# A change to a kernel

A Trainium2 kernel in raw Bass. Each change is traced through the code before it is run; then its result is given, and at the end why.

## The inputs

From the reference program:

~~~python
D_MODEL = 1024
BATCH = 1
SEQ = 256
DEPTH = 2
A_HEAD_DIM = 64
A_HEADS = D_MODEL // A_HEAD_DIM
DILATED_PAIRS = ((128, 1), (512, 4), (2048, 16))
DBLK = 128
MLA_HEADS = D_MODEL // 64
Q_RANK = 3 * D_MODEL // 8
KV_RANK = D_MODEL // 4
NOPE_DIM = 64
ROPE_DIM = 32
QK_DIM = NOPE_DIM + ROPE_DIM
V_DIM = 64
QBLK = 128
ROPE_THETA = 10000.0
N_EXPERTS = 64
N_GROUPS = 8
TOPK_GROUPS = 4
TOP_K = 6
EXPERT_DIM = D_MODEL // 4
SHARED_DIM = D_MODEL // 4
ROUTED_SCALE = 2.5
EXPERT_BLOCK = 256
NORM_EPS = 1e-6
kernel_name = 'yoco_dilated_mla_moe_adaln_block'
_drawn_inputs = setup_inputs
def setup_inputs(seed: int = 0) -> dict:
    key = jax.random.key(seed)
    ks = jax.random.split(key, 40)
    ctr = [0]
    def nxt():
        ctr[0] += 1
        return ks[ctr[0] - 1]
    f32 = jnp.float32
    D = D_MODEL
    n_a, n_b = _layer_split()
    def w(shape, fan_in, scale=1.0):
        return jax.random.normal(nxt(), shape, f32) * (scale * fan_in ** -0.5)
    def gain(shape):
        return 1.0 + 0.05 * jax.random.normal(nxt(), shape, f32)
    def small(shape, s):
        return s * jax.random.normal(nxt(), shape, f32)
    x = jax.random.normal(nxt(), (BATCH, SEQ, D), f32)
    c = jax.random.normal(nxt(), (BATCH, D), f32)
    pos = (jnp.arange(SEQ, dtype=jnp.int32)[None, :]
           + jax.random.randint(nxt(), (BATCH, 1), 0, 64, dtype=jnp.int32))
    return {
        'x': x, 'c': c, 'pos': pos,
        'ada_w': w((DEPTH, D, 6 * D), D, 0.5),
        'ada_b': small((DEPTH, 6 * D), 0.05),
        'norm1_g': gain((DEPTH, D)),
        'norm2_g': gain((DEPTH, D)),
        'a_w_qkv': w((n_a, D, 3 * A_HEADS * A_HEAD_DIM), D),
        'a_q_norm': gain((n_a, A_HEAD_DIM)),
        'a_k_norm': gain((n_a, A_HEAD_DIM)),
        'a_w_o': w((n_a, A_HEADS * A_HEAD_DIM, D), A_HEADS * A_HEAD_DIM),
        'kv_ada_w': w((D, 2 * D), D, 0.5),
        'kv_ada_b': small((2 * D,), 0.05),
        'kv_norm_g': gain((D,)),
        'kv_w_down': w((D, KV_RANK + ROPE_DIM), D),
        'kv_latent_norm': gain((KV_RANK,)),
        'kv_w_uk': w((KV_RANK, MLA_HEADS * NOPE_DIM), KV_RANK),
        'kv_w_uv': w((KV_RANK, MLA_HEADS * V_DIM), KV_RANK),
        'kv_k_norm': gain((QK_DIM,)),
        'b_w_dq': w((n_b, D, Q_RANK), D),
        'b_q_latent_norm': gain((n_b, Q_RANK)),
        'b_w_uq': w((n_b, Q_RANK, MLA_HEADS * QK_DIM), Q_RANK),
        'b_q_norm': gain((n_b, QK_DIM)),
        'b_w_o': w((n_b, MLA_HEADS * V_DIM, D), MLA_HEADS * V_DIM),
        'moe_w_router': w((DEPTH, D, N_EXPERTS), D),
        'moe_router_bias': small((DEPTH, N_EXPERTS), 0.01),
        'moe_w_gate_up': w((DEPTH, N_EXPERTS, D, 2 * EXPERT_DIM), D),
        'moe_w_down': w((DEPTH, N_EXPERTS, EXPERT_DIM, D), EXPERT_DIM),
        'moe_shared_gate_up': w((DEPTH, D, 2 * SHARED_DIM), D),
        'moe_shared_down': w((DEPTH, SHARED_DIM, D), SHARED_DIM),
    }
def setup_inputs(seed=0):
    import zlib
    import numpy as np
    out = dict(_drawn_inputs(seed))
    spreads = {}
    factors = {'kv_norm_g': 4.284,
     'kv_latent_norm': 3.358,
     'kv_k_norm': 5.584,
     'b_q_latent_norm': 4.97,
     'b_q_norm': 7.57}
    for name, (base, spread) in spreads.items():
        noise = np.random.default_rng([zlib.crc32(name.encode()), seed]).standard_normal(out[name].shape)
        drawn = base * np.exp(spread * noise) if base else spread * noise
        out[name] = __import__('jax').numpy.asarray(drawn.astype(out[name].dtype))
    for name, factor in factors.items():
        out[name] = (out[name] * factor).astype(out[name].dtype)
    return out
~~~

## The kernel

This version passes the check below. Parts that the changes do not touch are left out, as marked.

~~~python
import itertools
from contextlib import ExitStack
import numpy as np
import concourse.bass as bass
from concourse import mybir
P = 128
F32 = mybir.dt.float32
F32R = mybir.dt.float32r
I32 = mybir.dt.int32
ALU = mybir.AluOpType
ACT = mybir.ActivationFunctionType
AX_X = mybir.AxisListType.X
N = 256
NT = N // P
D = 1024
KT = D // P
H = 16
HD = 64
QR = 384
KVR = 256
ROPE = 32
QK = HD + ROPE
QW = 4 * QK
E = 64
# ... lines 25 to 27 left out
FE = 256
# ... lines 29 to 32 left out
ADA = 4 * 512
FIXED = 4
OVER = 32
# ... lines 36 to 38 left out
RING = 5
CH = 2048
SC = 3 * P
# ... lines 42 to 70 left out
def slots_in_turn(p):
    first = positions(p + 1)[0]
    turn = [4] + [(first + i) % 4 for i in range(4)]
    return [j % 4 if j < first else turn[(j - first) % 5] for j in range(E)]
GU_SLOT, DN_SLOT = slots_in_turn(SHARED_UP), slots_in_turn(SHARED_DOWN)
def earlier(slots, j):
# ... lines 77 to 88 stand in the diff
                  ("a_k_norm", 1), ("b_q_norm", 1), ("kv_k_norm", 1)):
    VR[_name] = (_at, _at + _n)
    _at += _n
NROWS = _at
NROWS_B = NROWS - P
def constants():
# ... lines 95 to 97 left out
    def put(name, value):
        c[:, CO[name][0]:CO[name][1]] = value
# ... lines 100 to 107 left out
    first = lambda e: E - 1 - e + 32768 * np.maximum(FIXED - e, 0)
    put("bonus_row", first(np.arange(E))[None, :])
    put("bonus_col", np.where(q < E, first(q), 0))
    put("rank_of", np.array(RANK_OF)[None, :])
    put("iota", np.arange(OVER)[None, :])
# ... lines 113 to 118 stand in the diff
def build(nc: bass.Bass, t: dict, out: bass.AP):
    with ExitStack() as ctx:
        sems = {}
        def sem(name):
            if name not in sems:
                sems[name] = ctx.enter_context(nc.semaphore(name))
            return sems[name]
        def sb(name, shape, dt=F32, scope=ctx):
            return scope.enter_context(nc.sbuf_tensor(name, shape, dt))
        bank = [ctx.enter_context(nc.psum_tensor(f"bank{i}", [P, 512], F32)) for i in range(8)]
        x = sb("x", [P, NT, D])
        xn = sb("xn", [P, NT, D])
        hT = sb("hT", [P, KT, N])
        gate = sb("gate", [P, 2, D])
        ring = sb("ring", [P, RING, CH])
# ... lines 134 to 136 left out
        qkv_w = w_gu_0 + [w_dn_both[:, :, :, :].rearrange("p u f d -> p (u f d)").rearrange("p (k n) -> p k n", k=KT)]
        w_router = sb("w_router", [P, 2, KT, E])
        cst = sb("cst", [P, NCONST])
        vcol = sb("vcol", [P, NROWS])
        bias_row = sb("bias_row", [P, 2, E])
        ropeg = sb("ropeg", [P, 2, ROPE])
        pos_q = sb("pos_q", [P, NT], I32)
        pos_qf = sb("pos_qf", [P, NT])
        csilu = sb("csilu", [P, KT])
        c_col = sb("c_col", [P, KT])
        mod = sb("mod", [P, 2 * 48 + 16])
        amp = sb("amp", [P, 5, KT])
# ... lines 149 to 151 left out
        def const(name, rows=P):
            return cst[0:rows, CO[name][0]:CO[name][1]]
        def col(name, i=0, n=1, rows=P):
            return vcol[0:rows, VR[name][0] + i:VR[name][0] + i + n]
        with ExitStack() as early:
            rows_a = sb("rows_a", [P, P], scope=early)
            rows_b = sb("rows_b", [P, P], scope=early)
            diag = sb("diag", [P, KT, P], scope=early)
            pos_k = sb("pos_k", [P, N], I32, scope=early)
            pos_kf = sb("pos_kf", [P, N], scope=early)
        with ExitStack() as att:
            qT = sb("qT", [P, H, N], scope=att)
            kT = sb("kT", [P, H, N], scope=att)
            v_sb = sb("v_sb", [P, NT, D], scope=att)
            negrel = sb("negrel", [P, SC], scope=att)
            smax = sb("smax", [P, H, NT], scope=att)
            nmax = sb("nmax", [P, H, NT], scope=att)
            lsum = sb("lsum", [P, H, NT], scope=att)
# ... lines 170 to 176 stand in the diff
                srs = sb("srs", [P, 8, 8], scope=first)
            with ExitStack() as heads:
# ... lines 179 to 181 left out
                acc = sb("acc", [P, ADA], scope=heads)
# ... lines 183 to 204 left out
        with ExitStack() as moe:
# ... lines 206 to 243 left out
            w_gu_1 = [sb(f"w_gu_1{u}", [P, KT, 2 * FE], scope=moe) for u in range(2)]
        junk = sb("junk", [P, D])
        def interleaved(h, j):
            return h[:, j // 2, :, :].rearrange("t k (c q) -> t c q k", c=KT)[:, 4 * (j % 2):4 * (j % 2) + 4, :, :]
# ... lines 248 to 254 stand in the diff
                if len(src.shape) == 2:
# ... lines 256 to 270 stand in the diff
        def by_rows(w):
            return w.rearrange("(k p) n -> p k n", p=P)
        def ada_chunks(g, k0, k1):
            for k in range(k0, k1):
                src, j = (t["ada_w"][g // 3], g % 3) if g < 6 else (t["kv_ada_w"], 0)
# ... lines 276 to 286 stand in the diff
                ada_chunks(4, 0, KT)
                kvd = by_rows(t["kv_w_down"])
# ... lines 289 to 301 left out
            sgu = by_rows(t["moe_shared_gate_up"][l])
            for j in range(2):
# ... lines 304 to 310 stand in the diff
            assert a + 1 < RING
            free = [r for r in range(RING) if r not in (a, a + 1)]
# ... lines 313 to 318 left out
        def slot(name):
# ... lines 320 to 325 stand in the diff
        def link(eng, ins):
            s = sem("chain_" + eng[0])
            eng[1] += 1
            ins.then_inc(s, 1)
            eng[2].wait_ge(s, eng[1])
        block = ctx.enter_context(nc.Block())
        @block.sync
        def _(sp):
            def load_chunks(names):
                for name in names:
                    i = number[name]
                    _, src, k, n = chunks[i]
# ... lines 338 to 343 stand in the diff
                    sp.wait_ge(sem(f"gu_done{l}"), 2 * PASS_OF[u] + 1 + half)
                elif GU_SLOT[j] == 4:
                    sp.wait_ge(sem("chunk_used"), number[("sgu", l, 1)] + 1)
                ks = slice(half * KT // 2, (half + 1) * KT // 2)
                sp.dma_start(gu_slot[l][GU_SLOT[j]][:, ks, :], gu_src[l](e)[:, ks, :])\
                  .then_inc(sem(f"gu_in{GU_SLOT[j]}{half}"), 16)
            def dn_load(l, j, e):
                u = earlier(DN_SLOT, j)
                if u is not None:
                    sp.wait_ge(sem(f"down_done{l}"), PASS_OF[u] + 1)
                elif DN_SLOT[j] == 2:
                    sp.wait_ge(sem("xT_ps"), 4 * (2 * l + 2))
                if DN_SLOT[j] == 4 and DN_SLOT.index(4) == j:
                    sp.wait_ge(sem("shared_done"), l + 1)
# ... lines 358 to 371 left out
            order = [c[0] for c in chunks]
            cut = [number[("sgu", 0, 1)] + 1, len(order)]
# ... lines 374 to 393 stand in the diff
                pass_loads(l, 1)
                sp.wait_ge(sem("order"), l + 1)
                for p in range(2, NP):
                    pass_loads(l, p)
                    if p == SHARED_DOWN:
                        sp.wait_ge(sem("chunk_used"), number[("sgu", l, 1)] + 1)
                        sp.dma_start(dn_slot[l][4][:, :, :], by_rows(t["moe_shared_down"][l])).then_inc(sem("sdn_in"), 16)
                sp.wait_ge(sem("table"), l + 1)
                sp.wait_ge(sem(f"gu_done{l}"), 2 * NP)
                sp.wait_ge(sem(f"down_done{l}"), NP)
                trips = sp.value_load(tab_i[0:1, ITEMS:ITEMS + 1], min_val=NP, max_val=NP + OVER // 2)
                with sp.If(trips > NP):
                    with sp.Fori(NP, trips) as p:
                        sp.wait_ge(sem(f"gu_done{l}"), 2 * p)
# ... lines 408 to 418 left out
            sp.wait_ge(sem("x_new"), 4)
            sp.dma_start(out.rearrange("b (t p) d -> p (b t) d", p=P), x[:, :, :]).then_inc(sem("stored"), 16)
            sp.wait_ge(sem("stored"), 16)
        @block.tensor
        def _(pe):
            def use(name):
                i = number[name]
                pe.wait_ge(sem(f"chunk_in{ring_of(i)}"), 16 * (i // RING + 1))
                return slot(name)
            def used(ins):
                ins.then_inc(sem("chunk_used"), 1)
            def mm(o, a, b, first, last):
# ... lines 431 to 437 stand in the diff
                        for ti in range(NT):
# ... lines 439 to 465 stand in the diff
                for g in range(2):
# ... lines 467 to 472 left out
            def attention(l, q_of, k_of):
# ... lines 474 to 497 left out
                for g in range(H // 2 + 3):
# ... lines 499 to 506 stand in the diff
                    if g == 8:
# ... lines 508 to 515 left out
                for c in range(4):
                    w = use(("wo", l, c))
                    for ti in range(NT):
                        for k in range(KT):
                            last = mm(bank[4 + c][:, ti * N:(ti + 1) * N], hT[:, k, ti * P:(ti + 1) * P], w[:, k, :],
# ... lines 521 to 526 stand in the diff
                                  k == 0, k == KT - 1)
# ... lines 528 to 544 left out
                mm(bank[4][:, E:2 * E], const("tri"), chosen[:, 1, :], False, True).then_inc(sem("ranks"), 1)
# ... lines 546 to 571 left out
                        pe.wait_ge(sem("order"), l + 1)
# ... lines 573 to 637 left out
                mm(bank[5][0:1, 128:128 + E], const("row")[0:E, :], hot[:, :], True, True).then_inc(sem("order_ps"), 1)
# ... lines 639 to 641 left out
                mm(bank[1][0:1, 132:133], flag[:, 3:4], const("ones")[0:E, 0:1], True, True).then_inc(sem("places"), 1)
# ... lines 643 to 658 left out
                mm(bank[1][0:1, 192:192 + OVER], const("row")[0:E, :], onehot[:, 4, :], True, True).then_inc(sem("over_ps"), 1)
# ... lines 660 to 684 left out
                with pe.If(trips > NP):
                    with pe.Fori(NP, trips) as p:
# ... lines 687 to 699 left out
                        for half in range(2):
                            for f in range(2):
                                for u in range(2):
                                    last = mm(bank[6 + half][u * C:(u + 1) * C, :], hhT[:, f, u * C:(u + 1) * C],
# ... lines 704 to 722 stand in the diff
                    pe.wait_ge(sem("qkT_sb"), c - 1)
# ... lines 724 to 748 stand in the diff
            attention(0, pair(qT), pair(kT))
# ... lines 750 to 754 left out
            for i, (name, b, n) in enumerate(((("kvd", 1, 0), 4, KVR), (("kvd", 1, 1), 5, ROPE), (("dq", 1, 0), 6, 256),
                                              (("dq", 1, 1), 7, QR - 256))):
                w = use(name)
                if b == 7:
                    pe.wait_ge(sem("mod_sb"), ADA_TURN[4] + 1)
# ... lines 760 to 817 left out
        def _(act):
            A = ["act", 0, act]
            def after(name):
                act.wait_ge(sem("chunk_used"), number[name] + 1)
            def copy(o, i, **kw):
# ... lines 823 to 832 stand in the diff
            def norm_root(n):
                if n == 0:
                    act.wait_ge(sem("x_in"), 16)
                    act.wait_ge(sem("const_in"), 16)
                else:
                    act.wait_ge(sem("x_new"), n)
                squares = junk[:, :] if n else hT[:, 0:D // N, :].rearrange("p k n -> p (k n)")
                for ti in range(NT):
                    link(A, nc.scalar.activation(squares, x[:, ti, :], ACT.Square, accum_out=small[:, ti:ti + 1]))
# ... lines 842 to 860 stand in the diff
                for g in range(2):
                    if l == 1 and g == 0:
                        act.wait_ge(sem("x_new"), 2)
                    for half in range(2):
# ... lines 865 to 872 stand in the diff
                for j in (1, 3):
                    act.wait_ge(sem("xT_ps"), 4 * n + j + 1)
                    for a, s0, dst in outs:
                        for kk in range(2):
                            k = 2 * j + kk
                            last = nc.scalar.activation(dst[:, k, :], bank[j][:, kk * N:(kk + 1) * N], ACT.Identity,
                                                        bias=mod[:, s0 + k:s0 + k + 1], scale=amp[:, a, k:k + 1])
                    last.then_inc(sem("hT_act"), 1)
# ... lines 881 to 887 stand in the diff
                    if g < H // 2:
# ... lines 889 to 906 left out
            def experts(l):
# ... lines 908 to 944 left out
                with act.If(trips > NP):
                    with act.Fori(NP, trips) as p:
                        act.wait_ge(sem(f"gath_done{l}"), p + 1)
                        for b, k in ((7, 4), (4, 0)):
                            last = copy(xg[l][0][:, k:k + 4, 0:P], bank[b][:, :].rearrange("p (k c) -> p k c", c=P))
# ... lines 950 to 971 stand in the diff
                        copy(qT[:, 2 * b:2 * b + 2, :].rearrange("p k n -> p (k n)"), src, scale=qk_gain[:, 0:1])\
# ... lines 973 to 978 stand in the diff
            act.wait_ge(sem("angles"), 1)
# ... lines 980 to 1039 left out
        def _(dve):
# ... lines 1041 to 1043 left out
                dve.wait_ge(sem("chunk_used"), number[name] + 1)
# ... lines 1045 to 1047 left out
            def modulation(g, a=None, s0=None, gain=None):
                bias = col("kv_ada_b", 0, 16) if g == 6 else col("ada_b", 16 * g, 16)
                dve.wait_ge(sem("ada_ps"), ADA_TURN[g] + 1)
                v.tensor_tensor(mod[:, 16 * g:16 * g + 16], bank[7][:, 0:16], bias, ALU.add).then_inc(sem("mod_sb"), 1)
                dve.wait_ge(sem("mod_sb"), ADA_TURN[g] + 1)
                if a is not None:
                    v.scalar_tensor_tensor(out=amp[:, a, :], in0=mod[:, s0:s0 + 8], scalar=1.0, in1=gain, op0=ALU.add,
                                           op1=ALU.mult).then_inc(sem("amp"), 1)
# ... lines 1056 to 1059 left out
                v.tensor_tensor(diag[:, :, :], const("ident").unsqueeze(1).broadcast_to([P, KT, P]),
                                mod[:, s0:s0 + 8].unsqueeze(2).broadcast_to([P, KT, P]), ALU.mult)\
                    .then_inc(sem("diag"), 1)
            def norm_scale(n):
                dve.wait_ge(sem("x_rt"), n + 1)
                link(V, v.reciprocal(small[:, 4:6], small[:, 2:4]))
                for ti in range(NT):
# ... lines 1067 to 1074 stand in the diff
                    for a, s0, dst in outs:
                        for kk in range(2):
                            k = 2 * j + kk
                            last = v.tensor_scalar(dst[:, k, :], bank[j][:, kk * N:(kk + 1) * N], amp[:, a, k:k + 1],
                                                   mod[:, s0 + k:s0 + k + 1], ALU.mult, ALU.add)
                    last.then_inc(sem("hT_dve"), 1)
# ... lines 1081 to 1087 stand in the diff
                    if g == 8 and l == 1:
                        modulation(5, 3, 80, col("norm2_g", 8, 8))
# ... lines 1090 to 1130 left out
            def experts(l):
# ... lines 1132 to 1198 left out
                v.scalar_tensor_tensor(out=keys[:, 0, :], in0=bank[5][0:E, 0:E], scalar=float(E), in1=const("bonus_row", E),
                                       op0=ALU.mult, op1=ALU.add)
# ... lines 1201 to 1205 left out
                v.tensor_scalar(hot[:, :], const("rank_of", E), rank[:, 0:1], None, ALU.is_equal)
# ... lines 1207 to 1222 left out
                v.tensor_copy(tab_i[:, 0:E], bank[5][0:1, 128:128 + E]).then_inc(sem("order"), 1)
# ... lines 1224 to 1228 left out
                    last = v.tensor_scalar(onehot[:, c, :], const("iota", E), place[:, c:c + 1], flag[:, c:c + 1],
                                           ALU.is_equal, ALU.mult)
# ... lines 1231 to 1305 left out
                ins.then_inc(sem("x_new"), 1)
# ... lines 1307 to 1329 stand in the diff
                    ins = v.tensor_scalar(acc[:, :], w, csilu[:, 0:1], None, ALU.mult)
                else:
                    ins = v.scalar_tensor_tensor(out=acc[:, :], in0=w, scalar=csilu[:, k:k + 1], in1=acc[:, :], op0=ALU.mult,
                                                 op1=ALU.add)
# ... lines 1334 to 1361 stand in the diff
            for ti in range(NT):
                link(V, v.tensor_scalar(ang[:, 0, ti, :], const("inv"), pos_qf[:, ti:ti + 1], None, ALU.mult))
# ... lines 1364 to 1371 left out
            v.tensor_scalar(a3, a3, -1.0, float(np.pi / 2), ALU.mult, ALU.add).then_inc(sem("angles"), 1)
# ... lines 1373 to 1456 left out
            nc.gpsimd.memset(rows_b[:, :], 0.0).then_inc(sem("rows_zero"), 1)
# ... lines 1458 to 1474 left out
~~~

## The check

Each version is built for the chip and then run in the instruction-level simulator with its race detector on. The run must end, and the outputs must be finite and agree with the reference within bounds. A version can fail by a data race, a semaphore race, a deadlock, NaN or inf, wrong values, a read of memory that it has not written, or a refusal by the build. The simulator fills memory that was never written with NaN and refuses most reads of bytes that still belong to an earlier tile.

## Change 1, to the kernel above

~~~diff
--- before.py
+++ after.py
@@ -77,12 +77,13 @@
     users = [i for i in range(j) if slots[i] == slots[j]]
     return users[-1] if users else None
 CO, _at = {}, 0
-for _name, _n in (("ident", P), ("tri", P), ("ones", P), ("logcount", SC), ("causal", SC), ("slot1", 96),
-                  ("iota", OVER), ("inv", ROPE // 2), ("quarters", 4), ("row", 1),
-                  ("bonus_row", E), ("bonus_col", 1), ("rank_of", E), ("eps", 1), ("halfpi", 1)):
+for _name, _n in (("ident", P), ("ones", P), ("quarters", 4), ("strips", 1), ("eps", 1), ("halfpi", 1),
+                  ("tri", P), ("logcount", SC), ("causal", SC), ("slot1", 96), ("iota", OVER), ("inv", ROPE // 2), ("row", 1),
+                  ("bonus_row", E), ("bonus_col", 1), ("rank_of", E)):
     CO[_name] = (_at, _at + _n)
     _at += _n
 NCONST = _at
+NCONST_A = CO["tri"][0]
 VR, _at = {}, 0
 for _name, _n in (("ada_b", 96), ("norm1_g", 16), ("norm2_g", 16), ("kv_ada_b", 16), ("kv_norm_g", 8),
                   ("b_q_latent_norm", 3), ("kv_latent_norm", 2), ("a_q_norm", 1),
@@ -113,6 +114,7 @@
     put("inv", np.power(np.float32(THETA), -np.arange(ROPE // 2, dtype=np.float32) / (ROPE // 2))[None, :])
     put("row", q)
     put("quarters", q == 32 * np.arange(4)[None, :])
+    put("strips", q % 32 == 0)
     put("eps", EPS)
     put("halfpi", np.pi / 2)
     return c
@@ -170,7 +172,7 @@
             rsum = sb("rsum", [P, H, NT], scope=att)
             ada_row = sb("ada_row", [P, 512], scope=att)
             with ExitStack() as first:
-                qkn = sb("qkn", [P, 3, NT * N], scope=first)
+                qkn = sb("qkn", [P, 4, NT * N], scope=first)
                 sq = sb("sq", [P, 2, NT * N], scope=first)
                 ssq = sb("ssq", [P, 8, 8], scope=first)
                 srt = sb("srt", [P, 8, 8], scope=first)
@@ -248,7 +250,7 @@
         def in_order(ps):
             return ps[:, :].rearrange("t (c q k) -> t c q k", c=4, k=KT)
         def rows_loads():
-            loads = []
+            loads_a, loads_b = [], []
             for name in ("ada_b", "norm1_g", "norm2_g", "kv_ada_b", "kv_norm_g", "b_q_latent_norm", "kv_latent_norm"):
                 r0, r1 = VR[name]
                 src = t[name]
@@ -256,15 +258,15 @@
                     src = src.rearrange("l (k p) -> (l k) p", p=P)
                 else:
                     src = src.rearrange("(k p) -> k p", p=P)
-                tile, off = (rows_a, 0) if r0 < P else (rows_b, P)
-                loads.append((tile[r0 - off:r1 - off, :], src))
+                tile, off, to = (rows_a, 0, loads_a) if r0 < P else (rows_b, P, loads_b)
+                to.append((tile[r0 - off:r1 - off, :], src))
             for name, n, reps in (("a_q_norm", HD, 2), ("a_k_norm", HD, 2), ("b_q_norm", QK, 1), ("kv_k_norm", QK, 1)):
                 src = t[name] if len(t[name].shape) == 2 else t[name].rearrange("(a n) -> a n", a=1)
                 r = VR[name][0] - P
                 for rep in range(reps):
-                    loads.append((rows_b[r:r + 1, rep * n:rep * n + n], src))
-            return loads
-        ROWS_IN = 16 * len(rows_loads())
+                    loads_b.append((rows_b[r:r + 1, rep * n:rep * n + n], src))
+            return loads_a, loads_b
+        ROWS_A, ROWS_B = rows_loads()
         chunks = []
         def chunk(name, src, k, n):
             chunks.append((name, src, k, n))
@@ -276,11 +278,14 @@
                 chunk(("ada", g, k), src.rearrange("(p k) n -> p k n", k=KT)[:, k:k + 1, j * ADA:(j + 1) * ADA], 1, ADA)
         ada_in_attention = (3, 5)
         def ada_by_pair(l, g):
-            k = {2: (0, 1), 3: (1, 3), 4: (3, 4), 5: (4, 6), 6: (6, 7), 7: (7, 8)}
+            k = ({4: (0, 2), 5: (2, 4), 6: (4, 6), 7: (6, 8)},
+                 {2: (0, 1), 3: (1, 3), 4: (3, 4), 5: (4, 6), 6: (6, 7), 7: (7, 8)})[l]
             return (ada_in_attention[l], *k[g]) if g in k else None
-        ADA_TURN = {0: 0, 1: 1, 2: 2, 6: 3, 3: 4, 4: 5, 5: 6}
-        AMP_TURN = {0: 1, 1: 2, 2: 4, 3: 5}
-        for g in (0, 1, 2, 6, 3):
+        ADA_TURN = {1: 4, 2: 5, 6: 6, 3: 7, 4: 8, 5: 9}
+        AMP_TURN = {1: 5, 2: 7, 3: 8}
+        SUMS_TURN = {1: 1, 2: 2, 6: 3}
+        BY_SUMS = {1: KT, 2: KT, 6: 4}
+        for g in (1, 2, 6, 3):
             ada_chunks(g, 0, KT)
         for l in range(2):
             if l == 1:
@@ -304,7 +309,7 @@
                 chunk(("sgu", l, j), sgu[:, :, j * 256:(j + 1) * 256], KT, 256)
         number = {c[0]: i for i, c in enumerate(chunks)}
         def ring_of(i):
-            return (i + 1) % RING
+            return (i + 4) % RING
         gu_slot, dn_slot, xg = [], [], []
         for l in range(2):
             a = ring_of(number[("sgu", l, 0)])
@@ -320,6 +325,15 @@
             i = number[name]
             _, _, k, n = chunks[i]
             return ring[:, ring_of(i), 0:k * n].rearrange("p (k n) -> p k n", k=k)
+        def ring_pair(r):
+            return ring[:, r:r + 2, :].rearrange("p a (k s n) -> p (a k) s n", s=2, n=N)
+        def as_block(w):
+            return w[:, :, :].rearrange("p a n -> p (a n)").rearrange("p (k s n) -> p k s n", s=2, n=N)
+        ada_0 = [ring_pair(0), ring_pair(2), as_block(w_gu_1[1]), as_block(kT)]
+        qkv_rows = [qkv_w[j // 2][:, :, :].rearrange("p k n -> p (k n)")[:, (j % 2) * CH:(j % 2 + 1) * CH]
+                    .rearrange("p (k n) -> p k n", k=2) for j in range(4)]
+        QKV_BANK = (0, 1, 2, 3, 6)
+        XT_BANK = (4, 5, 6, 4)
         GU_BANK = [2 if p == 1 else 5 for p in range(NP)]
         def loads(slots, l, j):
             return l * slots.count(slots[j]) + slots[:j + 1].count(slots[j])
@@ -338,6 +352,9 @@
                     if i >= RING:
                         sp.wait_ge(sem("chunk_used"), i - RING + 1)
                     sp.dma_start(slot(name), src).then_inc(sem(f"chunk_in{ring_of(i)}"), 16)
+            def qkv_piece(n):
+                sp.dma_start(qkv_w[n % 3][:, :, :], by_rows(t["a_w_qkv"][0])[:, :, n * 512:(n + 1) * 512])\
+                  .then_inc(sem(f"qkv_in{n}"), 16)
             def gu_load(l, j, e, half):
                 u = earlier(GU_SLOT, j)
                 if u is not None:
@@ -374,20 +391,50 @@
             done = 0
             for l in range(2):
                 if l == 0:
-                    load_chunks(order[0:8])
-                    for n in range(6):
-                        if n >= 3:
-                            sp.wait_ge(sem("qkv_ps"), 2 * (n - 3) + 2)
-                        sp.dma_start(qkv_w[n % 3][:, :, :], by_rows(t["a_w_qkv"][0])[:, :, n * 512:(n + 1) * 512])\
-                          .then_inc(sem(f"qkv_in{n % 3}"), 16)
-                        load_chunks(order[8 + 4 * n:12 + 4 * n])
-                    load_chunks(order[32:36])
+                    sp.dma_start(x[:, :, :], t["x"].rearrange("b (t p) d -> p (b t) d", p=P)).then_inc(sem("x_in"), 16)
+                    for j in range(4):
+                        by_p = t["ada_w"][0].rearrange("(p k) n -> p k n", k=KT)
+                        for s in range(2):
+                            sp.dma_start(ada_0[j][:, :, s, :], by_p[:, :, s * D + j * N:s * D + (j + 1) * N])\
+                              .then_inc(sem(f"ada_0_in{j}{s}"), 16)
+                        sp.dma_start(qkv_rows[j][:, :, :], by_rows(t["a_w_qkv"][0])[:, 2 * j:2 * j + 2, 0:D])\
+                          .then_inc(sem(f"qkv_rows_in{j}"), 16)
+                    sp.wait_ge(sem("rows_zero"), 1)
+                    for dst, src in ROWS_B:
+                        sp.dma_start(dst, src).then_inc(sem("rows_b_in"), 16)
+                    qkv_piece(2)
+                    sp.wait_ge(sem("qkv_rows_used"), 2)
+                    qkv_piece(3)
+                    sp.dma_start(cst[:, NCONST_A:NCONST], t["consts"][:, NCONST_A:NCONST]).then_inc(sem("mask_in"), 16)
+                    sp.dma_start(pos_k[:, :], t["pos"].broadcast_to([P, N])).then_inc(sem("mask_in"), 16)
+                    sp.dma_start(pos_q[:, :], t["pos"].rearrange("b (t p) -> p (b t)", p=P), allow_slow_non_contiguous=True)\
+                      .then_inc(sem("mask_in"), 16)
+                    load_chunks(order[0:1])
+                    sp.wait_ge(sem("ada_0_used"), 1)
+                    load_chunks(order[1:3])
+                    sp.wait_ge(sem("ada_0_used"), 2)
+                    load_chunks(order[3:5])
+                    sp.wait_ge(sem("qkv_ps"), 4)
+                    qkv_piece(4)
+                    load_chunks(order[5:9])
+                    sp.wait_ge(sem("qkv_ps"), 6)
+                    qkv_piece(5)
+                    done = number[("sgu", 0, 0)]
+                    load_chunks(order[9:done])
                     sp.wait_ge(sem("qkv_ps"), 12)
-                    done = 36
                 else:
                     load_chunks(order[done:number[("uq", 1, 0)]])
                     done = number[("uq", 1, 0)]
                 pass_loads(l, 0)
+                if l == 0:
+                    sp.dma_start(w_router[:, :, :, :].rearrange("p l k e -> p (l k) e"),
+                                 t["moe_w_router"].rearrange("l (k p) e -> p (l k) e", p=P)).then_inc(sem("router_in"), 16)
+                    for n in range(2):
+                        sp.dma_start(bias_row[:, n, :], t["moe_router_bias"][n:n + 1, :].broadcast_to([P, E]))\
+                          .then_inc(sem("router_in"), 16)
+                    sp.dma_start(ropeg[:, 0, :], t["b_q_norm"][0:1, HD:QK].broadcast_to([P, ROPE])).then_inc(sem("router_in"), 16)
+                    sp.dma_start(ropeg[:, 1, :], t["kv_k_norm"].rearrange("(a n) -> a n", a=1)[:, HD:QK].broadcast_to([P, ROPE]))\
+                      .then_inc(sem("router_in"), 16)
                 load_chunks(order[done:cut[l]])
                 done = cut[l]
                 sp.wait_ge(sem("x_new"), 2 * l + 1)
@@ -431,7 +478,7 @@
                 return nc.tensor.matmul(o, a, b, start=first, stop=last)
             def tr(o, a, rows=P):
                 return nc.tensor.transpose(o, a, const("ident")[0:rows, 0:rows])
-            def norm_transposes(n, wait=True):
+            def norm_transposes(n):
                 pe.wait_ge(sem("xn_ready"), 2 * n + 2)
                 for j in range(4):
                     for kk in range(2):
@@ -439,27 +486,26 @@
                             k = 2 * j + kk
                             last = tr(bank[j][:, kk * N + ti * P:kk * N + (ti + 1) * P], xn[:, ti, k * P:(k + 1) * P])
                     last.then_inc(sem("xT_ps"), 1)
-                if wait:
-                    pe.wait_ge(sem("hT_dve"), 2 * (n + 1))
-                    pe.wait_ge(sem("hT_act"), 2 * (n + 1))
+                pe.wait_ge(sem("hT_dve"), 2 * n + 4)
+                pe.wait_ge(sem("hT_act"), 2 * n)
             def ada_columns(g):
                 pe.wait_ge(sem("row_sb"), ADA_TURN[g] + 1)
                 for m in range(4):
                     last = mm(bank[7][:, m:m + 13:4], ada_row[:, m * P:(m + 1) * P], const("quarters"), True, True)
                 last.then_inc(sem("ada_ps"), 1)
-            def ada_sums(g):
+            def ada_sums(g, stop=True):
                 pe.wait_ge(sem("mod_sb"), ADA_TURN[g])
-                pe.wait_ge(sem("chunk_used"), number[("ada", g, KT - 1)] + 1)
+                pe.wait_ge(sem("chunk_used"), number[("ada", g, BY_SUMS[g] - 1)] + 1)
                 for q in range(4):
-                    last = mm(bank[7][32 * q:32 * q + 1, :], const("ones")[:, 0:1], acc[:, q * 512:(q + 1) * 512], True, True)
+                    last = mm(bank[7][32 * q:32 * q + 1, :], const("ones")[:, 0:1], acc[:, q * 512:(q + 1) * 512], True, stop)
                 last.then_inc(sem("ada_sums"), 1)
-            def ada_steps(g, k0, k1):
-                if k0 == 0 and ADA_TURN[g]:
+            def ada_steps(g, k0, k1, first=0):
+                if k0 == 0:
                     pe.wait_ge(sem("mod_sb"), ADA_TURN[g])
                 for k in range(k0, k1):
                     w = use(("ada", g, k))
                     for q in range(4):
-                        last = mm(bank[7][32 * q:32 * q + 1, :], csilu[:, k:k + 1], w[:, 0, q * 512:(q + 1) * 512], k == 0,
+                        last = mm(bank[7][32 * q:32 * q + 1, :], csilu[:, k:k + 1], w[:, 0, q * 512:(q + 1) * 512], k == first,
                                   k == KT - 1)
                     used(last)
             def gates(l):
@@ -499,8 +545,13 @@
                     if g < H // 2:
                         scores(g)
                         if l == 0 and g == 0:
-                            ada_sums(6)
+                            ada_columns(2)
                         if l == 0 and g == 1:
+                            ada_sums(6, stop=False)
+                            ada_steps(6, 4, 6, first=None)
+                        if l == 0 and g == 2:
+                            ada_steps(6, 6, KT, first=None)
+                        if l == 0 and g == 3:
                             ada_columns(6)
                         if ada_by_pair(l, g):
                             ada_steps(*ada_by_pair(l, g))
@@ -521,6 +572,7 @@
                                       k == 0, k == KT - 1)
                     used(last)
             def experts(l):
+                pe.wait_ge(sem("router_in"), 16 * 5)
                 for ti in range(NT):
                     for k in range(KT):
                         last = mm(bank[4][:, ti * E:(ti + 1) * E], hT[:, k, ti * P:(ti + 1) * P], w_router[:, l, k, :],
@@ -704,19 +756,58 @@
                                               dn_slot[l][u][:, f, half * 512:(half + 1) * 512], f == 0, f == 1)
                         last.then_inc(sem(f"down_done{l}"), 1)
                 scatter(trips, stop=True).then_inc(sem("routed"), 1)
+            def first_transposes(j):
+                if j == 3:
+                    pe.wait_ge(sem("hT_dve"), 1)
+                for kk in range(2):
+                    for ti in range(NT):
+                        k = 2 * j + kk
+                        last = tr(bank[XT_BANK[j]][:, kk * N + ti * P:kk * N + (ti + 1) * P], xn[:, ti, k * P:(k + 1) * P])
+                last.then_inc(sem("xT_ps"), 1)
+            def ada_block(j):
+                if j:
+                    pe.wait_ge(sem("mod_sb"), j)
+                for s in range(2):
+                    pe.wait_ge(sem(f"ada_0_in{j}{s}"), 16)
+                    for k in range(2):
+                        for q in range(4):
+                            last = nc.tensor.matmul(bank[7][32 * q:32 * q + 1, s * N:(s + 1) * N], csilu[:, 2 * q + k:2 * q + k + 1],
+                                                    ada_0[j][:, 2 * q + k, s, :], start=s == 0 and k == 0, stop=k == 1,
+                                                    skip_group_check=True)
+                last.then_inc(sem("ada_0_used"), 1)
+                pe.wait_ge(sem("row_sb"), j + 1)
+                for m in range(4):
+                    last = mm(bank[7][:, m:m + 1], ada_row[:, m * P:(m + 1) * P], const("strips"), True, True)
+                last.then_inc(sem("ada_ps"), 1)
+            def qkv_block(j):
+                pe.wait_ge(sem("hT_dve"), j + 1)
+                pe.wait_ge(sem(f"qkv_rows_in{j}"), 16)
+                for c in range(4):
+                    for ti in range(NT):
+                        for k in range(2):
+                            last = nc.tensor.matmul(bank[c][:, ti * N:(ti + 1) * N], hT[:, 2 * j + k, ti * P:(ti + 1) * P],
+                                                    qkv_rows[j][:, k, c * N:(c + 1) * N], start=j == 0 and ti == 0 and k == 0,
+                                                    stop=j == 3 and k == 1, skip_group_check=True)
+                    if j == 3:
+                        last.then_inc(sem("qkv_ps"), 1)
+                if j < 3:
+                    last.then_inc(sem("qkv_rows_used"), 1)
+            pe.wait_ge(sem("const_in"), 16)
+            pe.wait_ge(sem("rows_in"), 16 * len(ROWS_A))
+            tr(bank[0][:, 0:P], rows_a[:, :]).then_inc(sem("vcol_ps"), 1)
+            pe.wait_ge(sem("xn_ready"), 2)
+            for j in range(3):
+                first_transposes(j)
             pe.wait_ge(sem("csilu"), 1)
             pe.wait_ge(sem("bank_zero"), 1)
-            ada_steps(0, 0, 7)
-            pe.wait_ge(sem("const_in"), 16)
-            norm_transposes(0, wait=False)
-            pe.wait_ge(sem("rows_in"), ROWS_IN)
-            tr(bank[6][:, 0:P], rows_a[:, :])
-            nc.tensor.transpose(bank[6][:, P:NROWS], rows_b[0:NROWS_B, :], const("ident")[0:NROWS_B, 0:NROWS_B])\
+            for j in range(4):
+                ada_block(j)
+                qkv_block(j)
+                if j == 0:
+                    first_transposes(3)
+            pe.wait_ge(sem("rows_b_in"), 16 * len(ROWS_B))
+            nc.tensor.transpose(bank[5][:, 0:NROWS_B], rows_b[0:NROWS_B, :], const("ident")[0:NROWS_B, 0:NROWS_B])\
                 .then_inc(sem("vcol_ps"), 1)
-            ada_steps(0, 7, KT)
-            ada_columns(0)
-            pe.wait_ge(sem("hT_dve"), 2)
-            pe.wait_ge(sem("hT_act"), 2)
             def qk_transposes(c):
                 pe.wait_ge(sem("qkv_sb"), c + 1)
                 if c >= 2:
@@ -724,25 +815,26 @@
                 for b2 in range(2):
                     for ti in range(NT):
                         last = tr(bank[4 + c % 2][:, b2 * N + ti * P:b2 * N + (ti + 1) * P],
-                                  qkn[:, c % 3, ti * N + b2 * P:ti * N + (b2 + 1) * P])
+                                  qkn[:, c % 4, ti * N + b2 * P:ti * N + (b2 + 1) * P])
                 last.then_inc(sem("qkT_ps"), 1)
-            for c in range(12):
+            for c in range(4, 12):
                 if c % 2 == 0:
-                    pe.wait_ge(sem(f"qkv_in{c // 2 % 3}"), 16 * (c // 6 + 1))
+                    pe.wait_ge(sem(f"qkv_in{c // 2}"), 16)
                 w = qkv_w[c // 2 % 3][:, :, c % 2 * 256:c % 2 * 256 + 256]
-                if c >= 4:
-                    pe.wait_ge(sem("qkv_sb"), c - 3)
+                if c >= 5:
+                    pe.wait_ge(sem("qkv_sb"), c - 4)
                 for ti in range(NT):
                     for k in range(KT):
-                        last = mm(bank[c % 4][:, ti * N:(ti + 1) * N], hT[:, k, ti * P:(ti + 1) * P], w[:, k, :],
+                        last = mm(bank[QKV_BANK[c % 5]][:, ti * N:(ti + 1) * N], hT[:, k, ti * P:(ti + 1) * P], w[:, k, :],
                                   k == 0, k == KT - 1)
                 last.then_inc(sem("qkv_ps"), 1)
-                if c in (5, 9):
-                    ada_sums(c // 4)
-                if c in (6, 10):
-                    ada_columns(c // 4)
-                if 2 <= c < 10:
-                    qk_transposes(c - 2)
+                if c == 8:
+                    ada_sums(1)
+                if c == 9:
+                    ada_columns(1)
+                if c == 11:
+                    ada_sums(2)
+                qk_transposes(c - 4)
             pe.wait_ge(sem("qkv_sb"), 12)
             pe.wait_ge(sem("qkT_sb"), 8)
             pair = lambda tt: (lambda h: tt[HD * (h % 2):HD * (h % 2) + HD, h // 2, :])
@@ -823,10 +915,8 @@
                 return nc.scalar.activation(o, i, ACT.Copy, **kw)
             act.dma_start(c_col[:, :], t["c"].rearrange("b (p k) -> p (b k)", p=P))\
                .then_inc(sem("c_in"), 16)
-            act.dma_start(x[:, :, :], t["x"].rearrange("b (t p) d -> p (b t) d", p=P)).then_inc(sem("x_in"), 16)
-            act.dma_start(cst[:, :], t["consts"]).then_inc(sem("const_in"), 16)
-            act.wait_ge(sem("rows_zero"), 1)
-            for dst, src in rows_loads():
+            act.dma_start(cst[:, 0:NCONST_A], t["consts"][:, 0:NCONST_A]).then_inc(sem("const_in"), 16)
+            for dst, src in ROWS_A:
                 act.dma_start(dst, src).then_inc(sem("rows_in"), 16)
             act.wait_ge(sem("c_in"), 16)
             nc.scalar.activation(csilu[:, :], c_col[:, :], ACT.Silu).then_inc(sem("csilu"), 1)
@@ -842,19 +932,10 @@
                 nc.scalar.activation(small[:, 2:4], small[:, 0:2], ACT.Sqrt, bias=eps_c, scale=1.0 / D)\
                     .then_inc(sem("x_rt"), 1)
             norm_root(0)
-            act.dma_start(w_router[:, :, :, :].rearrange("p l k e -> p (l k) e"),
-                          t["moe_w_router"].rearrange("l (k p) e -> p (l k) e", p=P)).then_inc(sem("small_in"), 16)
-            for l in range(2):
-                act.dma_start(bias_row[:, l, :], t["moe_router_bias"][l:l + 1, :].broadcast_to([P, E])).then_inc(sem("small_in"), 16)
-            act.dma_start(ropeg[:, 0, :], t["b_q_norm"][0:1, HD:QK].broadcast_to([P, ROPE])).then_inc(sem("small_in"), 16)
-            act.dma_start(ropeg[:, 1, :], t["kv_k_norm"].rearrange("(a n) -> a n", a=1)[:, HD:QK].broadcast_to([P, ROPE]))\
-               .then_inc(sem("small_in"), 16)
-            act.dma_start(pos_k[:, :], t["pos"].broadcast_to([P, N])).then_inc(sem("small_in"), 16)
-            act.dma_start(pos_q[:, :], t["pos"].rearrange("b (t p) -> p (b t)", p=P), allow_slow_non_contiguous=True).then_inc(sem("small_in"), 16)
             def ada_rows(g):
-                if g in (1, 2, 6):
-                    act.wait_ge(sem("ada_sums"), ADA_TURN[g])
-                else:
+                if g in SUMS_TURN:
+                    act.wait_ge(sem("ada_sums"), SUMS_TURN[g])
+                if g != 1 and g != 2:
                     after(("ada", g, KT - 1))
                 copy(ada_row[:, :], bank[7][:, :]).then_inc(sem("row_sb"), 1)
             def gates(l):
@@ -865,8 +946,7 @@
                         act.wait_ge(sem("gate_ps"), 2 * (2 * l + g) + half + 1)
                         copy(gate[:, g, half * 512:(half + 1) * 512], bank[half][:, :]).then_inc(sem("gate_sb"), 1)
             def norm(n, outs):
-                if n:
-                    norm_root(n)
+                norm_root(n)
                 if n == 2:
                     ada_rows(4)
                 act.wait_ge(sem("amp"), AMP_TURN[n])
@@ -881,7 +961,7 @@
             def attention(l):
                 heads, pairs = H * l, H // 2 * l
                 for g in range(H // 2 + 3):
-                    if l == 0 and g == 1:
+                    if l == 0 and g == 3:
                         ada_rows(6)
                     if g == 8:
                         ada_rows(ada_in_attention[l])
@@ -950,22 +1030,22 @@
                         last.then_inc(sem(f"xg_ready{l}"), 1)
                         silu(p, 5)
                         y_high(p)
-            ada_rows(0)
-            norm(0, ((0, 0, hT),))
+            for j in range(4):
+                act.wait_ge(sem("ada_0_used"), j + 1)
+                copy(ada_row[:, :], bank[7][:, :]).then_inc(sem("row_sb"), 1)
             for c in range(12):
-                if c in (6, 10):
-                    ada_rows(c // 4)
+                if c == 9:
+                    ada_rows(1)
                 if c < 8:
                     act.wait_ge(sem("qkv_ps"), c + 1)
                     if c >= 2:
                         act.wait_ge(sem("ssq"), c - 1)
-                    nc.scalar.activation(sq[:, c % 2, :], bank[c % 4][:, :], ACT.Square).then_inc(sem("sq"), 1)
-                if c < 8:
+                    nc.scalar.activation(sq[:, c % 2, :], bank[QKV_BANK[c % 5]][:, :], ACT.Square).then_inc(sem("sq"), 1)
                     act.wait_ge(sem("ssq"), c + 1)
                     nc.scalar.activation(srt[:, c, :], ssq[:, c, :], ACT.Sqrt, bias=eps_c, scale=1.0 / HD)\
                         .then_inc(sem("srt"), 1)
-                if 2 <= c < 10:
-                    b = c - 2
+                if c >= 4:
+                    b = c - 4
                     act.wait_ge(sem("qkT_ps"), b + 1)
                     src = bank[4 + b % 2][:, :]
                     if b < 4:
@@ -973,6 +1053,7 @@
                             .then_inc(sem("qkT_sb"), 1)
                     else:
                         copy(kT[:, 2 * b - 8:2 * b - 6, :].rearrange("p k n -> p (k n)"), src).then_inc(sem("qkT_sb"), 1)
+            ada_rows(2)
             attention(0)
             norm(1, ((1, 24, hT),))
             experts(0)
@@ -1067,8 +1148,7 @@
                     v.tensor_scalar(xn[:, ti, :], x[:, ti, :], small[:, 4 + ti:5 + ti], None, ALU.mult)\
                         .then_inc(sem("xn_ready"), 1)
             def norm(n, outs):
-                if n:
-                    norm_scale(n)
+                norm_scale(n)
                 dve.wait_ge(sem("amp"), AMP_TURN[n])
                 for j in (0, 2):
                     dve.wait_ge(sem("xT_ps"), 4 * n + j + 1)
@@ -1081,7 +1161,9 @@
             def attention(l):
                 heads, pairs = H * l, H // 2 * l
                 for g in range(H // 2 + 1):
-                    if g == 2 and l == 0:
+                    if g == 1 and l == 0:
+                        modulation(2, 1, 32, col("norm2_g", 0, 8))
+                    if g == 4 and l == 0:
                         modulation(6, 4, 104, col("kv_norm_g", 0, 8))
                     if g == 8 and l == 0:
                         modulation(3, 2, 56, col("norm1_g", 8, 8))
@@ -1307,23 +1389,34 @@
                 dve.wait_ge(sem("x_new"), 2 * l + 2)
             norm_scale(0)
             dve.wait_ge(sem("vcol_ps"), 1)
-            link(V, v.tensor_copy(vcol[:, :], bank[6][:, 0:NROWS]))
+            link(V, v.tensor_copy(vcol[:, 0:P], bank[0][:, 0:P]))
+            shift_scale = mod[:, 0:16].rearrange("p (s k) -> p s k", s=2)
+            for j in range(4):
+                ks = slice(2 * j, 2 * j + 2)
+                dve.wait_ge(sem("ada_ps"), j + 1)
+                v.tensor_tensor(shift_scale[:, :, ks], bank[7][:, 0:4].rearrange("p (s k) -> p s k", s=2),
+                                col("ada_b", 0, 16).rearrange("p (s k) -> p s k", s=2)[:, :, ks], ALU.add).then_inc(sem("mod_sb"), 1)
+                dve.wait_ge(sem("mod_sb"), j + 1)
+                v.scalar_tensor_tensor(out=amp[:, 0, ks], in0=shift_scale[:, 1, ks], scalar=1.0, in1=col("norm1_g", 2 * j, 2),
+                                       op0=ALU.add, op1=ALU.mult).then_inc(sem("amp"), 1)
+                dve.wait_ge(sem("amp"), j + 1)
+                dve.wait_ge(sem("xT_ps"), j + 1)
+                for kk in range(2):
+                    k = 2 * j + kk
+                    last = v.tensor_scalar(hT[:, k, :], bank[XT_BANK[j]][:, kk * N:(kk + 1) * N], amp[:, 0, k:k + 1], mod[:, k:k + 1],
+                                           ALU.mult, ALU.add)
+                last.then_inc(sem("hT_dve"), 1)
+            dve.wait_ge(sem("vcol_ps"), 2)
+            link(V, v.tensor_copy(vcol[:, P:NROWS], bank[5][:, 0:NROWS_B]))
             link(V, v.memset(qk_gain[:, 1:2], QK ** -0.5))
             link(V, v.tensor_tensor(qk_gain[:, 0:1], col("a_q_norm"), col("a_k_norm"), ALU.mult))
             link(V, v.tensor_scalar(qk_gain[:, 0:1], qk_gain[:, 0:1], HD ** -0.5, None, ALU.mult))
             link(V, v.scalar_tensor_tensor(out=qk_gain[0:HD, 1:2], in0=col("b_q_norm", rows=HD), scalar=QK ** -0.5,
                                            in1=col("kv_k_norm", rows=HD), op0=ALU.mult, op1=ALU.mult))
-            modulation(0, 0, 8, col("norm1_g", 0, 8))
-            norm(0, ((0, 0, hT),))
-            dve.wait_ge(sem("small_in"), 7 * 16)
-            link(V, v.tensor_copy(pos_kf[:, :], pos_k[:, :]))
-            link(V, v.tensor_copy(pos_qf[:, :], pos_q[:, :]))
-            v.tensor_scalar(negrel[:, 0:P], pos_kf[:, 0:P], pos_qf[:, 0:1], None, ALU.subtract)
-            link(V, v.tensor_scalar(negrel[:, P:SC], pos_kf[:, :], pos_qf[:, 1:2], None, ALU.subtract))
             def ada_step(g, k):
                 i = number[("ada", g, k)]
                 if k == 0 and g != 1:
-                    dve.wait_ge(sem("ada_sums"), ADA_TURN[g] - 1)
+                    dve.wait_ge(sem("ada_sums"), SUMS_TURN[g] - 1)
                 dve.wait_ge(sem(f"chunk_in{ring_of(i)}"), 16 * (i // RING + 1))
                 w = slot(("ada", g, k))[:, 0, :]
                 if k == 0:
@@ -1334,28 +1427,34 @@
                 ins.then_inc(sem("chunk_used"), 1)
                 dve.wait_ge(sem("chunk_used"), i + 1)
             dve.wait_ge(sem("csilu"), 1)
+            BY_DVE = {c: [(1, 2 * c - 8), (1, 2 * c - 7)] for c in range(4, 8)}
+            BY_DVE[8], BY_DVE[9], BY_DVE[10] = ([(2, k) for k in r] for r in (range(0, 3), range(3, 6), range(6, 8)))
+            BY_DVE[11] = [(6, k) for k in range(4)]
             for c in range(12):
-                if c == 7:
+                if c == 10:
                     modulation(1)
-                if c == 11:
-                    modulation(2, 1, 32, col("norm2_g", 0, 8))
                 if c < 8:
                     dve.wait_ge(sem("sq"), c + 1)
                     v.tensor_reduce(ssq[:, c, :], sq[:, c % 2, :].rearrange("p (g d) -> p g d", d=HD), AX_X, ALU.add)\
                         .then_inc(sem("ssq"), 1)
                     dve.wait_ge(sem("srt"), c + 1)
                     link(V, v.reciprocal(srs[:, c, :], srt[:, c, :]))
-                    if c >= 3:
-                        dve.wait_ge(sem("qkT_ps"), c - 2)
-                    v.tensor_tensor(qkn[:, c % 3, :].rearrange("p (g d) -> p g d", d=HD),
-                                    bank[c % 4][:, :].rearrange("p (g d) -> p g d", d=HD),
+                    if c >= 4:
+                        dve.wait_ge(sem("qkT_ps"), c - 3)
+                    v.tensor_tensor(qkn[:, c % 4, :].rearrange("p (g d) -> p g d", d=HD),
+                                    bank[QKV_BANK[c % 5]][:, :].rearrange("p (g d) -> p g d", d=HD),
                                     srs[:, c, :].unsqueeze(2).broadcast_to([P, 8, HD]), ALU.mult).then_inc(sem("qkv_sb"), 1)
                 else:
                     dve.wait_ge(sem("qkv_ps"), c + 1)
-                    v.tensor_copy(v_sb[:, :, (c - 8) * N:(c - 7) * N], bank[c % 4][:, :].rearrange("p (t n) -> p t n", t=NT))\
+                    v.tensor_copy(v_sb[:, :, (c - 8) * N:(c - 7) * N], bank[QKV_BANK[c % 5]][:, :].rearrange("p (t n) -> p t n", t=NT))\
                         .then_inc(sem("qkv_sb"), 1)
-                for k in (2 * c % KT, 2 * c % KT + 1):
-                    ada_step((1, 2, 6)[c // 4], k)
+                for g, k in BY_DVE.get(c, ()):
+                    ada_step(g, k)
+            dve.wait_ge(sem("mask_in"), 16 * 3)
+            link(V, v.tensor_copy(pos_kf[:, :], pos_k[:, :]))
+            link(V, v.tensor_copy(pos_qf[:, :], pos_q[:, :]))
+            v.tensor_scalar(negrel[:, 0:P], pos_kf[:, 0:P], pos_qf[:, 0:1], None, ALU.subtract)
+            link(V, v.tensor_scalar(negrel[:, P:SC], pos_kf[:, :], pos_qf[:, 1:2], None, ALU.subtract))
             attention(0)
             norm(1, ((1, 24, hT),))
             experts(0)
~~~

### Trace

1. Hunks in order.
   - Constants: reordered, `strips` added, `NCONST_A = CO["tri"][0]`.
   - `qkn` goes from 3 to 4 slots (+2 KiB, in scope `first`).
   - `rows_loads` is split into `ROWS_A` and `ROWS_B`.
   - Turn tables: ada group 0 leaves the chunk list; `ring_of` shifts from `i + 1` to `i + 4`.
   - New views `ada_0` (ring pairs, `w_gu_1[1]`, `kT`), `qkv_rows`, `QKV_BANK`, `XT_BANK`.
   - SP: `x`, `ada_0`, `qkv_rows`, `ROWS_B`, second half of `cst`, `pos_k`, `pos_q` and router loads move to its queue, with semaphores `mask_in`, `router_in`, `rows_b_in`, `ada_0_in*`, `qkv_rows_in*`.
   - PE: `first_transposes`, `ada_block`, `qkv_block`; the c loop starts at 4; qk transposes lag by 4.
   - ACT: the small loads are removed; four `ada_row` copies; `b = c - 4`.
   - DVE: per-block modulation; `BY_DVE`; the `pos_kf`, `pos_qf` and `negrel` code moves from before the c loop to after it.

2. Ring slots. Chunk 0 goes to slot 4, chunks 1 and 2 to 0 and 1, chunks 3 and 4 to 2 and 3. `load_chunks(order[1:3])` waits `ada_0_used` 1 (frees `ring_pair(0)`), and `order[3:5]` waits 2 (frees `ring_pair(2)`). Eight chunks are gone: (i - 8 + 4) mod 5 equals (i + 1) mod 5, so later chunks keep their slots. Closed.

3. Constants and rows. The first part of `cst` holds ident, ones, quarters, strips, eps, halfpi, all that the opening needs. `rows_a` has 96 + 16 + 16 = 128 rows, so its transpose reads only loaded rows. `ROWS_B` follows `rows_zero`. Closed.

4. Accumulation in bank 7. In `ada_block`, `start=s == 0 and k == 0` clears the whole 2 KiB bank in quadrant q, so s = 1, k = 0 finds clear bits in columns 256 to 511 and overwrites; the Trainium skill's PSUM page states this per bank and quadrant. Only partition 32q is written per quadrant. `strips` sums the four strip rows, each holding two of eight k. The other rows are finite after `bank_zero` and have weight 0. The next block waits `mod_sb` j, after DVE read the columns. `qkv_block` starts each bank only at j = 0, ti = 0, k = 0, and ti = 1 overwrites clear bits. Closed.

5. Bank reuse. Bank 0 holds the vcol transpose; `qkv_block(0)` waits `hT_dve` 1, which DVE issues after the linked bank 0 copy. `XT_BANK[3]` is 4, guarded by `hT_dve` 1. Bank 5 takes the `rows_b` transpose after `hT_dve` 4; `qk_transposes(1)` rewrites it after `qkv_sb` 2, later on DVE than the linked vcol copy. Bank 6 takes c = 4 after `hT_dve` 4. From c = 5, `qkv_sb` >= c - 4 covers the previous user of `QKV_BANK[c % 5]`. Closed.

6. Counts. `mod_sb` and `ada_ps` reach 4 in the blocks, so `ADA_TURN[1] = 4` agrees; `amp` reaches 4, and group 2 makes 5 (`AMP_TURN[1]`), group 6 makes 6, then 7 and 8. `hT_dve` is 4 after the first norm, then +2: n = 1 waits 6; `hT_act` waits 2. Both agree.

7. Could the c loop deadlock? SP passes `qkv_rows_used` 2, sends piece 3, then chunk 0. `qkv_ps` 4 frees piece 4. `order[5:9]` needs `chunk_used` up to 4, which DVE makes at c = 4 and 5 with piece 2 already sent. Piece 5 needs `qkv_ps` 6, met by c = 5. At c = 8, `ada_sums(1)` needs `chunk_used` 8, from DVE c = 7, which needs `qkT_ps` 4, posted by PE at c = 7. At c = 9 `ada_columns(1)` needs `row_sb` 5, and ACT does `ada_rows(1)` at its c = 9 before that trip's copy. At c = 11 `ada_sums(2)` needs `mod_sb` 5, from DVE c = 10. DVE c = 11 overwrites `acc` after `ada_sums` 2. No cycle.

8. Where do `pos_k` and `pos_kf` live? They are in `with ExitStack() as early:`, which ends before `with ExitStack() as att:` opens; a tensor is released when its context exits, so `qT`, the first tensor of `att`, takes that space. From the common base: `rows_a` 0 to 511, `rows_b` 512 to 1023, `diag` 1024 to 5119, `pos_k` 5120 to 6143, `pos_kf` 6144 to 7167. `qT` is 16 x 256 x 4 = 16384 bytes, 1024 per head slot, so `pos_k` is `qT[:, 5, :]` and `pos_kf` is `qT[:, 6, :]`. The choice of `kT` rather than `qT` for `ada_0[3]` fits this aliasing.

9. Does `rows_b` survive it? PE transposes it before c = 4, and ACT first writes `qT` after `qkT_ps` 1, later on PE with `qkv_sb` and the transposes' completion order between. Closed.

10. Does `pos_k` survive it? Its DMA on SP increments only `mask_in`. The only printed wait is `dve.wait_ge(sem("mask_in"), 16 * 3)`, now after the whole c loop. ACT meanwhile executes `copy(qT[:, 2 * b:2 * b + 2, :]...)`. At c = 6, b = 2, it writes slots 4 and 5, bytes 4096 to 6143, after `qkT_ps` 3. The chain to `qkT_ps` 3 holds `qkv_sb` 3, `qkv_in2`, `qkv_in3` and chunk semaphores, and none is `mask_in`. Piece 3 is issued before `pos_k`; chunk 0 after it. The DMA skill page says two DMAs through the same engine are not ordered. The ACT write and the DMA write of the same bytes are likely unordered.

11. The old order had DVE wait `small_in` 112 and convert the positions before its first c trip, ahead of any `qT` write. That protection left with the moved block.

12. Even if the DMA lands early, DVE after the loop reads `pos_k` from bytes ACT has overwritten with q values, then writes `pos_kf` over `qT[:, 6, :]`. PE enters attention after `qkv_sb` 12 and `qkT_sb` 8, both reachable before that DVE write, so slot 6's later read is not visibly protected at the start either. Wrong values would follow even on a benign schedule.

13. Remaining: `w_gu_1[1]` as a staging block depends on the unprinted moe layout and is not judged. Router loads wait `router_in` 80 on PE: five DMAs, agreeing.

14. Weighing. Banks, counts and progress close. The moved position block does not: `pos_k` and `pos_kf` alias `qT` slots 5 and 6, and the `pos_k` DMA is likely unordered with the ACT copy at b = 2. The likely unordered pair is met during the c loop, before the corrupted `negrel` reaches an output, so a data race is forecast ahead of wrong values.

Verdict before the run: it fails with a data race (chance of passing: 13 in 100).

### Result

The version read memory that it had not written, or went out of bounds.

~~~text
RuntimeError: Attempt to read data for sbuf tensor pos_k (id: 30) accessed memory that's potentially conflicting with
  - qT (line 129, 
~~~

## Trying a fix

Steps 8 to 12 found it. The message, cut after qT, refuses DVE's read of `pos_k`: its bytes 5120 to 6143 are `qT[:, 5, :]`. Conversion must finish before `qkv_sb` lets any `qT` copy run; restoring the block before the c loop also protects `pos_kf`.

~~~diff
--- before.py
+++ after.py
@@ -1414,4 +1414,9 @@
             link(V, v.scalar_tensor_tensor(out=qk_gain[0:HD, 1:2], in0=col("b_q_norm", rows=HD), scalar=QK ** -0.5,
                                            in1=col("kv_k_norm", rows=HD), op0=ALU.mult, op1=ALU.mult))
+            dve.wait_ge(sem("mask_in"), 16 * 3)
+            link(V, v.tensor_copy(pos_kf[:, :], pos_k[:, :]))
+            link(V, v.tensor_copy(pos_qf[:, :], pos_q[:, :]))
+            v.tensor_scalar(negrel[:, 0:P], pos_kf[:, 0:P], pos_qf[:, 0:1], None, ALU.subtract)
+            link(V, v.tensor_scalar(negrel[:, P:SC], pos_kf[:, :], pos_qf[:, 1:2], None, ALU.subtract))
             def ada_step(g, k):
                 i = number[("ada", g, k)]
@@ -1451,9 +1456,4 @@
                 for g, k in BY_DVE.get(c, ()):
                     ada_step(g, k)
-            dve.wait_ge(sem("mask_in"), 16 * 3)
-            link(V, v.tensor_copy(pos_kf[:, :], pos_k[:, :]))
-            link(V, v.tensor_copy(pos_qf[:, :], pos_q[:, :]))
-            v.tensor_scalar(negrel[:, 0:P], pos_kf[:, 0:P], pos_qf[:, 0:1], None, ALU.subtract)
-            link(V, v.tensor_scalar(negrel[:, P:SC], pos_kf[:, :], pos_qf[:, 1:2], None, ALU.subtract))
             attention(0)
             norm(1, ((1, 24, hT),))
~~~

DVE now waits `mask_in` 48 and reads both positions before it posts `qkv_sb` 1, on which the first `qT` copy depends through `qkT_ps` 1. No deadlock arises: SP issues these loads after `qkv_rows_used` 2, which PE posts before DVE reaches this block. No space or semaphore total changes. The remaining risk is a second fault hidden behind this one, in attention or in the layout of the left-out lines. Chance of passing: 80 in 100.

The patched version passed the check.

The pass confirms that converting before the c loop closes the refused read; the patched version was not run on a chip. The repair cures the fault: `pos_k` has landed and both tensors are last read before any `qT` copy. It gives up the late conversion, so DVE waits for the three `mask_in` loads before c = 0. Giving both position tensors bytes that no other tensor writes before the conversion would also mend it and keep the move, if SBUF has room. The try's "must finish before `qkv_sb` lets any `qT` copy run" asks for more than the bytes need: only ACT's b = 2 copy writes on `pos_k`, and only its b = 3 copy on `pos_kf`.

## Why change 1 failed

The rule under "The check" decides: the simulator refuses most reads through a tensor whose bytes have passed to another. Closing `early` frees its bytes to `att`, so what an `early` tensor holds may be read only until an `att` tensor is first written on those same bytes. Before the change, DVE's wait for `small_in` and its conversions preceded c = 0, and so every `qkv_sb` post on which a `qT` copy depends.

On a chip. With the move, `negrel` would be built from q values, and `pos_kf` would overwrite head data (not run).

The trace in hindsight. Steps 8 and 12 found the aliasing and the late read. Step 14 went wrong in the class: "so a data race is forecast ahead of wrong values". It left out of the ranking the stated rule that the simulator "refuses most reads of bytes that still belong to an earlier tile".

The printed order made that read certain to come late: DVE reaches `tensor_copy(pos_kf...)` only after its c = 7 trip, whose wait for `sq` 8 lies behind ACT's b = 2 copy on ACT's queue. The message reports no race of the DMA write. The patched version has DVE wait for `mask_in` and convert the positions before it posts `qkv_sb` 1, so step 12's corruption does not remain.

A slip in step 10 changes nothing: the chain to `qkT_ps` 3 holds no chunk semaphore. Chunk waits precede ACT's b = 2 copy through `ssq` 7, which DVE posts after its steps at c = 4 and 5.

To carry over. When a change moves a read of a tensor from a closed allocation scope past writes to a later scope, work out which tensor took its bytes and whether the read now follows that tensor's first write there; most reads certain to come late are refused as stale reads.
